# A change to a kernel

A Trainium2 kernel in raw Bass. Each change is traced through the code before it is run; then its result is given, and at the end why.

## The inputs

From the reference program:

~~~python
D_MODEL = 1024
BATCH = 1
SEQ = 512
DEPTH = 1
N_MEM = 256
A_HEADS = 4
A_HEAD_DIM = 64
A_V_DIM = 2 * A_HEAD_DIM
B_GROUPS = ((128, 1), (512, 4), (2048, 16))
B_HEADS_PER_GROUP = 4
B_HEAD_DIM = 128
C_HEADS = 4
C_HEAD_DIM = 128
N_BRANCHES = 3
BRANCH_WIDTH = 512
D_FF = -(-8 * D_MODEL // (3 * 256)) * 256
Q_BLOCK = 128
EPS = 1e-6
ALIBI_MAX_BIAS = 8.0
A_QK_COLS = A_HEADS * 2 * A_HEAD_DIM
A_V_COLS = A_HEADS * A_V_DIM
B_COLS = len(B_GROUPS) * B_HEADS_PER_GROUP * B_HEAD_DIM
C_Q_COLS = C_HEADS * C_HEAD_DIM
IN_SIZES = (A_QK_COLS, A_QK_COLS, A_V_COLS, B_COLS, B_COLS, B_COLS, C_Q_COLS)
D_IN = sum(IN_SIZES)
DEPTH_2 = 2
CHUNK = 64
D_MIX = D_MODEL
D_A = D_MIX // 2
D_B = D_MIX - D_A
HGRN_KDIM = 128
HGRN_HEADS = D_A // HGRN_KDIM
HGRN_VDIM = D_A // HGRN_HEADS
POOL_WINDOWS = (2, 4, 8, 16)
POOL_GROUPS = len(POOL_WINDOWS)
POOL_CH = D_B // POOL_GROUPS
D_IN_2 = 4 * D_A + D_B
D_FF_2 = ((8 * D_MODEL // 3) + 127) // 128 * 128
XA_HEADS = 4
def setup_inputs(seed=0):
    out = dict(first_inputs(seed))
    for name, value in second_inputs(seed + 1).items():
        if name != "x":
            out[name + "_2"] = value
    return out
def setup_inputs(seed=0):
    import zlib
    import numpy as np
    out = dict(_drawn_inputs(seed))
    spreads = {}
    factors = {'b_gate': 8.0,
     'a_q_norm': 4.396,
     'a_k_norm': 4.758,
     'a_lambda_k1': 8.0,
     'a_lambda_q2': 8.0,
     'a_subln': 4.902,
     'b_q_norm': 8.0,
     'b_k_norm': 8.0,
     'mem_norm': 8.0,
     'c_q_norm': 8.0,
     'c_k_norm': 8.0,
     'norm_ffn': 2.847,
     'xa_norm_2': 5.387,
     'mem_norm_2': 3.686,
     'ffn2_norm_2': 4.833}
    for name, (base, spread) in spreads.items():
        noise = np.random.default_rng([zlib.crc32(name.encode()), seed]).standard_normal(out[name].shape)
        drawn = base * np.exp(spread * noise) if base else spread * noise
        out[name] = __import__('jax').numpy.asarray(drawn.astype(out[name].dtype))
    for name, factor in factors.items():
        out[name] = (out[name] * factor).astype(out[name].dtype)
    return out
~~~

## The kernel

This version passes the check below. Parts that the changes do not touch are left out, as marked.

~~~python
import math
from contextlib import ExitStack
import numpy as np
import concourse.bass as bass
from concourse import mybir
P = 128
F32 = mybir.dt.float32
F32R = mybir.dt.float32r
U8 = mybir.dt.uint8
ACT = mybir.ActivationFunctionType
ALU = mybir.AluOpType
AX = mybir.AxisListType
T = 512
NT = T // P
D = 1024
DC = D // P
# ... lines 17 to 19 left out
NHEAD = 4
# ... lines 21 to 23 left out
BIAS_SLOTS = 4
# ... lines 25 to 29 left out
def column_plan():
    plan, at = {}, 0
# ... lines 32 to 38 left out
        plan[name] = (at, n)
        at += n
    return plan, at
COLS, NCOL = column_plan()
class Schedule:
# ... lines 44 to 46 left out
        self.njobs = 0
# ... lines 48 to 52 left out
    def step(self, kind, /, **a):
        if kind in ("refresh", "memfresh", "hsq"):
            a["sq"] = self.nsq % SQS
            a["sq_free"] = self.sq_reader.get(a["sq"])
            self.nsq += 1
            self.sq_reader[a["sq"]] = (("hsum", a["id"]) if kind == "hsq" else
                                       ("xs" if kind == "refresh" else "ms", (a["n"], a["m"])))
        if kind in ("refresh", "memfresh") and a["m"] == 0:
            a["ssum_free"] = self.last_sum
        if kind in ("rstd", "rstdm"):
            self.last_sum = ("sum", (kind, a["n"]))
        self.steps.append((kind, a))
    def unit(self, name, l, tiles):
        self.units.append((name, l, tiles))
    def job(self, tile0, nk, /, **a):
        j = self.njobs
        self.njobs += 1
        self.step("job", j=j, tile0=tile0, nk=nk, **a)
        norms, self.norms = self.norms, []
        for kind, n in norms:
            self.step(kind, n=n)
        self.step("evac", j=j, tile0=tile0, nk=nk, **a)
        self.flush()
# ... lines 76 to 82 stand in the diff
        for go in later:
            go()
    def defer(self, go):
        self.later.append(go)
def spread(work, slots):
    state = [0, 0]
    def fill():
        state[1] += 1
        upto = len(work) * min(state[1], slots) // slots
        while state[0] < upto:
            state[0] += 1
            work[state[0] - 1]()
    return fill
def build_schedule():
    s = Schedule()
    step, column = s.step, s.column
    step("setup")
# ... lines 100 to 107 stand in the diff
        s.defer(lambda: step("hnorm", id=id, src=src, gain=gain, ones=ones, n=n, dim=dim, sq=sq))
    def vturn(**a):
        s.defer(lambda: step("vturn", **a))
    needx = {k: [("xl", (0, k))] for k in range(DC)}
    for h in range(NHEAD):
# ... lines 113 to 119 stand in the diff
        j = column("w_gate", 0, 8 * n + m, rhs="x", n=T, evac="scale", dst=dst, free=list(free))
        step("gate", n=n, m=m, dst=dst, need=("evac", j))
    ntiles = 0
    def attend(tiles, work, after_pv=None):
        nonlocal ntiles
        kind = tiles[0]["kind"]
        ahead = 1 if kind in "AB" else 2
        before = ntiles - 1
        fill = spread(work, 20 if kind == "X" else 2 * len(tiles))
        def turn(a):
            step("turn", **a)
            fill()
            if a["t"] == NT - 1:
                step("pv", **a)
                if after_pv:
                    after_pv(a["h"])
        for k, a in enumerate(tiles):
# ... lines 137 to 153 stand in the diff
        if i < 2 * NHEAD * NT:
            kind, rest = ("A", i) if i < NHEAD * NT else ("B", i - NHEAD * NT)
            step("bias", kind=kind, i=i, h=rest // NT, t=rest % NT)
# ... lines 157 to 167 left out
    def b_jobs(h):
        out = []
        for g in range(3):
            for w, (c, gain) in enumerate((("Q", "b_q_norm"), ("K", "b_k_norm"))):
                def go(g=g, w=w, c=c, gain=gain):
                    dst = (f"B{c}{h % 2}", g)
                    free = [("score", b_tiles[h - 2][-1]["i"])] if h >= 2 else []
                    j = column("w_in", 0, 12 + 12 * w + 4 * g + h, rhs="x", n=T, evac="scale", dst=dst, free=free)
                    hnorm((f"B{c}{g}", h), dst, gain, "ones", T, P, [("evac", j)])
                out.append(go)
            def go(g=g):
                nv = 3 * h + g
                free = [("v", ("B", *divmod(nv - 2, 3)))] if nv >= 2 else [("v", ("A", 2 + nv))]
                j = column("w_in", 0, 36 + 4 * g + h, rhs="x", n=T, evac="scale", dst=("VT", nv % 2), free=free)
                vturn(id=("B", h, g), src=("VT", nv % 2), nt=NT, dst=(f"BV{h % 2}", g), need=("evac", j),
                      dfree=[("pv", b_tiles[h - 2][-1]["i"])] if h >= 2 else [])
# ... lines 184 to 187 left out
    a_tiles = [dict(kind="A", h=h, t=t, need=[("hn", ("AQ", h)), ("hn", ("AK", h))], need_v=[("v", ("A", h))])
               for h in range(NHEAD) for t in range(NT)]
# ... lines 190 to 201 left out
    for h in range(NHEAD):
        def go(h=h):
            j = column("w_in", 0, 48 + h, rhs="x", n=T, evac="scale", dst=("CQ", h))
            hnorm(("CQ", h), ("CQ", h), "c_q_norm", "ones", T, P, [("evac", j)])
        c_queries.append(go)
    for h in range(NHEAD):
        attend(b_tiles[h], b_jobs(h + 1) if h + 1 < NHEAD else c_queries)
# ... lines 209 to 215 stand in the diff
    norms, s.norms = s.norms, []
    branch(1, "OB", lambda m: ("GT", m % 2), False)
    s.norms = norms
    needm = {k: [("ml", (0, k))] for k in range(DC)}
    for h in range(NHEAD):
        j = column("w_mem_kv", 0, h, rhs="mem", n=NM, evac="scalem", dst=("CK", h), need=needm)
# ... lines 222 to 225 left out
        vturn(id=("C", h), src=("VT", h % 2), nt=NM // P, dst=("CV", h), need=("evac", j))
# ... lines 227 to 234 left out
        need = {k: [("ylo", k)] for k in range(DC)} if m == 0 else {}
        j = column("w_out", 0, m, rhs="y", n=T, evac="resid", m=m, c=1.0, need=need)
        step("refresh", n=norm, m=m, gain="norm_ffn", need=("evac", j))
    def ffn(w1, w3, w2, l, c, n, gain_next, back=False):
# ... lines 239 to 247 left out
        for m in range(DC):
            j = s.job(t1 + m * NF, NF, rhs="h", n=T, evac="back" if back else "resid", m=m, c=c, first=(m == 0), norm=n)
            step("refresh", n=n + 1, m=m, gain=gain_next, need=("x", m) if back else ("evac", j))
    ffn("w_ffn_gate", "w_ffn_up", "w_ffn_down", 0, 1.0, 1, "ffn1_norm_2_0", back=True)
    norm = 2
    for l in range(LAYERS):
        ffn("ffn1_w1_2", "ffn1_w3_2", "ffn1_w2_2", l, 0.5, norm, f"mix_norm_2_{l}")
        norm += 1
        s.norms.append(("rstd", norm))
# ... lines 257 to 265 stand in the diff
                            column("w_in_2", l, 4 * w + h, rhs="x", n=T, evac="scale", dst=(f"{c}{pr}", hh), need=needx)
                            needx = {}
                        else:
                            free = [("v", (l, h - 2))] if h >= 2 else []
                            j = column("w_in_2", l, 8 + h, rhs="x", n=T, evac="scale", dst=("HVT", hh), free=free)
                            vturn(id=(l, h), src=("HVT", hh), nt=NT, dst=(f"HV{pr}", hh), need=("evac", j))
                    out.append(go)
            return out
        def pool_job(g):
            column("w_in_2", l, 16 + g, rhs="x", n=T, evac="scale", dst=("U", 0))
            step("poolsum", l=l, g=g)
# ... lines 277 to 289 stand in the diff
                step("hsq", id=("H", l, h), src=(f"HO{pr}", hh), n=T, need=[("ho", (l, h))])
                sq = s.steps[-1][1]["sq"]
                return lambda: step("hnorm", id=("H", l, h), src=(f"HO{pr}", hh), gain=f"hgrn_norm_2_{l}:{h}",
                                    ones="ones", n=T, dim=P, sq=sq)
            def end(hh):
                h = 2 * pr + hh
                step("hgate", l=l, pr=pr, hh=hh)
                step("split", id=("M", l, h), src=(f"HO{pr}", hh), dst=("MIX", h), need=[("hgated", (l, h))])
            step("hout", l=l, pr=pr, hh=0)
# ... lines 299 to 348 stand in the diff
        queries = []
        for c in range(DC):
            def go(c=c):
                nonlocal needx
                column("xa_wq_2", l, c, rhs="x", n=T, evac="scale", dst=("XQ", c), need=needx)
                jq[c] = s.njobs - 1
                needx = {}
            queries.append(go)
        for go in queries[:4]:
# ... lines 358 to 373 left out
class Counts:
# ... lines 375 to 378 left out
    def mark(self, name, key, n=1):
        self.now[name] = self.now.get(name, 0) + n
        self.at[(name, key)] = self.now[name]
    def value(self, name, key):
        if self.known is None:
            return 1
        return self.known[(name, key)]
RAISES = {
# ... lines 387 to 389 left out
    "dve": ["setup", "xs", "xl", "rstd", "ms", "ml", "rstdm", "evac", "x", "hrec", "hn", "max", "nmax", "pn", "pvd",
            "olo", "y", "ylo", "fg", "fu", "fm", "fhh", "fhl", "fin", "hprep", "qkt", "lvd", "ho", "hgated",
# ... lines 392 to 404 stand in the diff
        def sig(name, key=None):
            counts.mark(name, key)
            last[engine_of[name]] = (sems[name], counts.now[name])
            return sems[name], 1
        def on(name, key=None):
            return sems[name], counts.value(name, key)
# ... lines 411 to 414 left out
        def fixed(name, shape, dt=F32):
# ... lines 416 to 422 left out
        X = fixed("x_res", [P, DC, T])
        xh_at = top[0]
        XH = fixed("x_hi", [P, DC, T], F32R)
        XL = fixed("x_lo", [P, DC, T], F32R)
# ... lines 427 to 430 left out
        cols = fixed("cols", [P, NCOL])
        ones = fixed("ones", [P, P])
        halves = fixed("halves", [P, P])
        ident = fixed("ident", [P, P])
        masks = fixed("masks", [P, 7, P], U8)
        poolrec = fixed("poolrec", [P, 4, 16])
        small = fixed("small", [P, 96])
        arena = top[0]
        def area(name, kb, shape, dt=F32):
# ... lines 440 to 446 stand in the diff
        BQ = [area(f"b_q{s}", o, [P, 3, T]) for s, o in ((0, 24), (1, 0))]
        BK = [area(f"b_k{s}", o + 6, [P, 3, T]) for s, o in ((0, 24), (1, 0))]
        BV = [area(f"b_v{s}", o + 12, [P, 3, T]) for s, o in ((0, 24), (1, 0))]
        OBH, OBL = (area(n, o, [P, NHEAD, T], F32R) for n, o in (("ob_hi", 42), ("ob_lo", 50)))
        BIAS = area("bias", 58, [P, BIAS_SLOTS, 768])
        CQ = area("c_q", 24, [P, NHEAD, T])
        CK = area("c_k", 32, [P, NHEAD, NM])
        CV = area("c_v", 36, [P, NHEAD, NM])
# ... lines 455 to 467 left out
        PT = area("probs_t", 78, [P, 6, T])
# ... lines 469 to 474 left out
        HQ = [area(f"h_q{s}", o, [P, 2, T]) for s, o in ((0, 0), (1, 42))]
        HF = [area(f"h_f{s}", o, [P, 2, T]) for s, o in ((0, 4), (1, 46))]
# ... lines 477 to 479 left out
        HG = [area(f"h_g{s}", o, [P, 2, T]) for s, o in ((0, 24), (1, 50))]
# ... lines 481 to 485 left out
        MIXH, MIXL = (area(n, o, [P, DC, T], F32R) for n, o in (("mix_hi", 62), ("mix_lo", 78)))
        UB = area("pool_u", 94, [P, 3, T])
# ... lines 488 to 494 stand in the diff
        XOH, XOL = (area(n, o, [P, DC, T], F32R) for n, o in (("xo_hi", 32), ("xo_lo", 48)))
        YH, YL = (area(n, o, [P, DC, T], F32R) for n, o in (("y_hi", 32), ("y_lo", 48)))
        bufs = {"AQ": AQ, "AK": AK, "AV": AV, "AO": AO, "VT": VT, "GT": GT, "Y": X, "CQ": CQ, "CK": CK, "CV": CV,
                "BQ0": BQ[0], "BQ1": BQ[1], "BK0": BK[0], "BK1": BK[1], "BV0": BV[0], "BV1": BV[1],
                "HQ0": HQ[0], "HQ1": HQ[1], "HF0": HF[0], "HF1": HF[1], "HG0": HG[0], "HG1": HG[1],
# ... lines 500 to 517 left out
        PS = ctx.enter_context(nc.psum_tensor("ps", [P, 8, T], F32))
        flat = PS[:, :, :].rearrange("p b n -> p (b n)")
        S = flat[:, 0:2 * T]
        TR = flat[:, 2 * T:4 * T]
        O = PS[:, 7, :]
        def bank(j):
            return PS[:, 4 + j % 3, :]
        def job_done(a):
            end = a["tile0"] + a["nk"]
            return on("unit_free", end // UT - 1) if end % UT == 0 else on("job_mid", a["j"])
        jobs = [a for k, a in SCHEDULE.steps if k == "job"]
        def probs(a):
# ... lines 530 to 532 left out
        kinds = {"A": 4, "B": 6, "C": 2, "X": 2}
        def out_key(a):
            return ("X", a["l"], 2 * a["h"]) if a["kind"] == "X" else (a["kind"], a["h"])
# ... lines 536 to 549 stand in the diff
                    load(i, c)
            assert NU % step
            for c in range(NU % step):
                load(NU // step, c)
            for m in range(DC):
                sp.wait_ge(*on("fin", m))
                sp.dma_start(dram["out"][:, m, :], X[:, m, :]).then_inc(sems["d_out"], 16)
            sp.wait_ge(sems["d_out"], 16 * DC)
# ... lines 558 to 585 left out
        def _(pe):
# ... lines 587 to 590 left out
            def three(out, hi, lo, xhi, xlo, start, stop):
                pe.matmul(out, hi, xhi, start=start, stop=False)
                pe.matmul(out, hi, xlo, start=False, stop=False)
                return pe.matmul(out, lo, xhi, start=False, stop=stop)
            def norm_sum(kind, norm):
# ... lines 596 to 598 left out
                wait_free("O")
                pe.matmul(O[:, 0:n], ones[:, :], SSUM[:, 0:n], start=True, stop=True)\
                    .then_inc(*sig("sum", (kind, norm)))
# ... lines 602 to 612 stand in the diff
                    xhi, xlo = parts[a["rhs"]]
                    n = a["n"]
                    out = bank(a["j"])[:, 0:n]
                    if a["j"] >= 3:
                        pe.wait_ge(*on("evac", a["j"] - 3))
                    for k in range(a["nk"]):
                        tile = a["tile0"] + k
# ... lines 620 to 632 stand in the diff
                            mm.then_inc(*sig("job_mid", a["j"]))
                elif kind == "hnorm":
                    pe.wait_ge(*on("hsq", a["id"]))
                    wait_free("O")
                    lhs = halves if a["ones"] == "halves" else ones
# ... lines 638 to 640 left out
                elif kind == "vturn":
# ... lines 642 to 644 left out
                    for t in range(a["nt"]):
                        mm = pe.transpose(TR[:, t * P:(t + 1) * P], src[:, t * P:(t + 1) * P], ident[:, :])
                    mm.then_inc(*sig("vt", a["id"]))
                    free["T0"] = ("v", a["id"])
                elif kind == "score":
                    i, h, t, what = a["i"], a["h"], a["t"], a["kind"]
                    if t == 0:
                        for key in a["need"]:
                            pe.wait_ge(*on(*key))
# ... lines 654 to 659 left out
                    if what == "A":
                        for c in range(2):
                            r = slice(64 * c, 64 * c + 64)
                            mm = pe.matmul(sc[:, c * T:(c + 1) * T], AQ[r, h, tt], AK[r, h, :], start=True, stop=True)
                    elif what == "B":
                        q, k = BQ[h % 2], BK[h % 2]
                        pe.matmul(sc[:, 0:T], q[:, 0, tt], k[:, 0, :], start=True, stop=True)
                        for g in (1, 2):
                            o = T + (g - 1) * P
                            mm = pe.matmul(sc[:, o:o + P], q[:, g, tt], k[:, g, tt], start=True, stop=True)
                    elif what == "C":
                        mm = pe.matmul(sc, CQ[:, h, tt], CK[:, h, :], start=True, stop=True)
                    else:
                        for c in range(2):
                            mm = pe.matmul(sc, XQ[:, 2 * h + c, tt], XK[:, 2 * h + c, :],
                                           start=(c == 0), stop=(c == 1))
                    mm.then_inc(*sig("score", i))
                    for b in slots:
                        free[f"S{b}"] = ("nmax", i) if what in "AB" else ("exp", i)
                elif kind == "turn":
# ... lines 680 to 682 left out
                    for c in range(kinds[a["kind"]]):
                        mm = pe.transpose(TR[:, c * P:(c + 1) * P], probs(a)[:, c * P:(c + 1) * P], ident[:, :])
                    mm.then_inc(*sig("turned", i))
# ... lines 686 to 688 left out
                elif kind == "pv":
                    i, h, what = a["i"], a["h"], a["kind"]
                    pe.wait_ge(*on("pt", i))
                    for key in a["need_v"]:
                        pe.wait_ge(*on(*key))
                    wait_free("O")
                    if what == "A":
                        for c in range(NT):
                            mm = pe.matmul(O, AV[:, h, c * P:(c + 1) * P], PT[:, c, :], start=(c == 0), stop=(c == NT - 1))
                    elif what == "B":
# ... lines 699 to 705 left out
                        for c in range(1, NT):
                            mm = pe.matmul(O, v[:, 0, c * P:(c + 1) * P], PT[:, c, :], start=False, stop=(c == NT - 1))
                    elif what == "C":
                        for c in range(2):
                            mm = pe.matmul(O, CV[:, h, c * P:(c + 1) * P], PT[:, c, :], start=(c == 0), stop=(c == 1))
                    else:
                        for c in range(2):
                            mm = pe.matmul(O, XV[:, 2 * h, c * P:(c + 1) * P], PT[:, c, :], start=(c == 0), stop=(c == 1))
                        mm.then_inc(*sig("pv", (i, 0)))
                        wait_free("T1")
                        for c in range(2):
                            mm = pe.matmul(TR[:, T:2 * T], XV[:, 2 * h + 1, c * P:(c + 1) * P], PT[:, c, :],
# ... lines 718 to 721 left out
                elif kind == "ffn":
# ... lines 723 to 725 left out
                    def gate_up(i):
                        for jj in range(2):
                            for w, (name, first) in enumerate((("fg", fg0), ("fu", fu0))):
# ... lines 729 to 732 left out
                                for k in range(DC):
# ... lines 734 to 737 left out
                                    mm = three(PS[:, c, :], whi[r][:, cc], wlo[r][:, cc], XH[:, k, :], XL[:, k, :],
# ... lines 739 to 749 left out
                elif kind == "level":
                    l, pr, li = a["l"], a["pr"], a["li"]
                    slots, out = (("S0", "S1"), S) if li % 2 == 0 else (("T0", "T1"), TR)
                    pe.wait_ge(*on("hprep", (l, pr)) if li == 0 else on("qkt", (l, pr, li)))
                    wait_free(*slots)
                    q, k = (HQ[pr], HK) if li == 0 else (QT, KT)
                    for hh in range(2):
                        o = hh * T
                        if 1 <= li <= 7:
                            size = 1 << (li - 1)
                            for c in range(NT):
                                def second(ap):
                                    return ap.rearrange("p (b two h) -> p b two h", two=2, h=size)[:, :, 1, :]
                                mm = pe.matmul(second(out[:, o + c * P:o + (c + 1) * P]), k[:, hh, c * P:(c + 1) * P],
# ... lines 764 to 771 left out
                        for sc, t0, t1, at in pairs:
                            w = (t1 - t0) * P
                            mm = pe.matmul(out[:, o + at * P:o + at * P + w], k[:, hh, sc * P:(sc + 1) * P],
                                           q[:, hh, t0 * P:t1 * P], start=True, stop=True)
                    mm.then_inc(*sig("lev", (l, pr, li)))
                    for slot in slots:
                        free[slot] = ("lvd", (l, pr, li))
                elif kind == "hout":
# ... lines 780 to 789 left out
                    for t, group in enumerate(terms):
                        for x, (sc, w) in enumerate(group):
                            mm = pe.matmul(O[:, t * P:(t + 1) * P], v[:, sc * P:(sc + 1) * P], w, start=(x == 0),
                                           stop=(x == len(group) - 1))
                    mm.then_inc(*sig("ho_mm", (l, 2 * pr + hh)))
                    free["O"] = ("ho", (l, 2 * pr + hh))
                elif kind == "pool":
                    l, g = a["l"], a["g"]
                    pe.wait_ge(*on("ptmp", (l, g)))
                    pe.wait_ge(sems["d_poolw"], 16 * (l + 1))
                    wait_free("O")
                    pe.matmul(O, PW[:, g, :], UB[:, pool_slot(g), :], start=True, stop=True).then_inc(*sig("pool_mm", (l, g)))
                    free["O"] = ("pooled", (l, g))
        @block.scalar
        def _(act):
            def copy(out, in_, scale=1.0):
                return act.activation(out, in_, ACT.Copy, scale=scale)
            def root(n):
                act.wait_ge(*on("sum", ("rstd", n)))
                act.activation(RSTD[:, :], O, ACT.Sqrt, bias=EPS, scale=1.0 / D).then_inc(*sig("sd", n))
# ... lines 810 to 818 stand in the diff
                    act.activation(small[:, 12:20], small[:, 12:20], ACT.Exp).then_inc(*sig("lb_exp"))
# ... lines 820 to 827 stand in the diff
                        act.wait_ge(*on(*a["sq_free"]))
                    act.activation(SQ[:, a["sq"], :], X[:, m, :], ACT.Square).then_inc(*sig("sq", (n, m)))
                    if a["gain"] != "final_norm_2":
                        copy(XH[:, m, :], X[:, m, :], col(a["gain"], m)).then_inc(*sig("xh", (n, m)))
# ... lines 832 to 837 stand in the diff
                        for x in range(2):
                            act.dma_start(MRAW2[x][:, :, :], dram["mem1"][:, 4 * x:4 * x + 4, :])\
                                .then_inc(sems["d_mem"], 16)
# ... lines 841 to 846 stand in the diff
                    copy(hi[:, m, :], raw_m, col(a["gain"], m)).then_inc(*sig("mh", (n, m)))
                elif kind == "rstd":
                    root(a["n"])
                elif kind == "rstdm":
                    act.wait_ge(*on("sum", (kind, a["n"])))
                    act.activation(RSTDM[:, :], O[:, 0:NM], ACT.Sqrt, bias=EPS, scale=1.0 / D).then_inc(*sig("msd", a["n"]))
                elif kind == "hsq":
                    for key in a["need"]:
                        act.wait_ge(*on(*key))
# ... lines 856 to 865 left out
                elif kind == "vturn":
                    act.wait_ge(*on("vt", a["id"]))
                    for key in a.get("dfree", []):
                        act.wait_ge(*on(*key))
                    copy(buf(a["dst"]), TR[:, 0:a["nt"] * P]).then_inc(*sig("v", a["id"]))
                elif kind == "gate":
                    act.wait_ge(*on(*a["need"]))
                    act.activation(buf(a["dst"]), buf(a["dst"]), ACT.Sigmoid,
                                   bias=col("b_gate", 8 * a["n"] + a["m"])).then_inc(*sig("gate", (a["n"], a["m"])))
                elif kind == "bias":
                    i, w = a["i"], T if a["kind"] == "A" else 768
                    if i >= BIAS_SLOTS:
                        act.wait_ge(*on("nmax", i - BIAS_SLOTS))
                    act.dma_start(BIAS[:, i % BIAS_SLOTS, 0:w], dram["bias" + a["kind"]][a["h"], :, a["t"]])\
                        .then_inc(d_bias[i % BIAS_SLOTS], 16)
                elif kind == "score":
# ... lines 882 to 889 left out
                    elif what == "B":
                        p = probs(a)[:, 0:768]
                        act.activation(p, p, ACT.Exp, bias=nmx[:, 0:1], accum_out=tot[:, 0:1]).then_inc(*sig("exp", i))
                    else:
                        act.wait_ge(*on("turned", a.get("before", i - SPS)))
# ... lines 895 to 897 left out
                elif kind == "turn":
                    i, t, nk = a["i"], a["t"], kinds[a["kind"]]
# ... lines 900 to 902 left out
                    copy(PT[:, 0:nk, t * P:(t + 1) * P],
                         TR[:, 0:nk * P].rearrange("p (c q) -> p c q", c=nk)).then_inc(*sig("pt", i))
                elif kind == "pv":
                    i, h, what = a["i"], a["h"], a["kind"]
                    if what == "X":
# ... lines 908 to 910 left out
                        copy(XOH[:, 2 * h + 1, :], TR[:, T:2 * T]).then_inc(*sig("ohi", ("X", a["l"], 2 * h + 1)))
# ... lines 912 to 914 left out
                elif kind == "split":
                    for key in a["need"]:
                        act.wait_ge(*on(*key))
                    hi = (OAH if a["dst"][0] == "OA" else MIXH)[:, a["dst"][1], :]
                    copy(hi, buf(a["src"])).then_inc(*sig("ohi", a["id"]))
                elif kind == "evac" and a["evac"] == "branch" and a["b"] == 2:
                    act.wait_ge(*on("y", (2, a["m"])))
                    copy(YH[:, a["m"], :], X[:, a["m"], :]).then_inc(*sig("yhi", a["m"]))
                elif kind == "reload":
                    act.wait_ge(*on("ylo", DC - 1))
                    act.wait_ge(*own("act"))
                    act.dma_start(X[:, :, :], dram["x"]).then_inc(sems["d_reload"], 16)
# ... lines 927 to 940 left out
                elif kind == "poolload":
                    act.wait_ge(*on(*a["after"]))
                    act.dma_start(PW[:, :, :], dram["pool_w"][:, a["l"]]).then_inc(sems["d_poolw"], 16)
                elif kind == "hprep":
                    l, pr = a["l"], a["pr"]
                    act.wait_ge(*on(*a["need"]))
                    if pr:
                        act.wait_ge(*on("lvd", (l, 0, 9)))
# ... lines 949 to 954 stand in the diff
            def after_own():
                if "dve" in last:
                    dve.wait_ge(*own("dve"))
            def rstd(n):
                dve.wait_ge(*on("sd", n))
# ... lines 960 to 967 stand in the diff
                    for name, c in (("a_q_norm", 64 ** -0.5), ("b_q_norm", P ** -0.5), ("c_q_norm", P ** -0.5),
                                    ("a_subln", 1.0 - LAMBDA_INIT)):
                        dve.tensor_scalar(col(name), col(name), c, None, ALU.mult).then_inc(*sig("setup", name))
                    l0, l1 = (cols[:, COLS[f"lb_logits_2_{l}"][0]:COLS[f"lb_logits_2_{l}"][0] + 4] for l in range(2))
                    mx, e0, e1, tot = small[:, 8:12], small[:, 12:16], small[:, 16:20], small[:, 20:24]
                    dve.tensor_tensor(mx, l0, l1, ALU.max).then_inc(*sig("setup", "lbm"))
                    after_own()
                    dve.tensor_tensor(e0, l0, mx, ALU.subtract).then_inc(*sig("setup", "lbd0"))
                    dve.tensor_tensor(e1, l1, mx, ALU.subtract).then_inc(*sig("setup", "lbd"))
                    dve.wait_ge(*on("lb_exp"))
                    dve.tensor_tensor(tot, e0, e1, ALU.add).then_inc(*sig("setup", "lbs"))
                    after_own()
                    dve.reciprocal(small[:, 24:28], tot).then_inc(*sig("setup", "lbr"))
                    after_own()
                    dve.memset(small[:, 28:32], 0.0).then_inc(*sig("setup", "lb0"))
                    dve.memset(small[:, 32:36], 1.0).then_inc(*sig("setup", "lb0n"))
                    dve.tensor_tensor(small[:, 36:40], e1, small[:, 24:28], ALU.mult).then_inc(*sig("setup", "lb1"))
                    dve.tensor_tensor(small[:, 40:44], e0, small[:, 24:28], ALU.mult).then_inc(*sig("setup", "lb1n"))
# ... lines 986 to 991 stand in the diff
                    w = NM if mem else T
                    sq = SQ[:, a["sq"], 0:w]
# ... lines 994 to 1002 left out
                    if a["gain"] != "final_norm_2":
                        src, hi, lo = mem_tensors(n, m) if mem else (X[:, m, :], XH, XL)
                        dve.wait_ge(*on("mh" if mem else "xh", (n, m)))
                        dve.scalar_tensor_tensor(lo[:, m, :], src, col(a["gain"], m),
                                                 hi[:, m, :].bitcast(F32), ALU.mult, ALU.subtract)\
# ... lines 1008 to 1013 left out
                elif kind == "evac":
                    out = bank(a["j"])[:, 0:a["n"]]
                    m = a.get("m")
                    for key in a.get("free", []):
                        dve.wait_ge(*on(*key))
# ... lines 1019 to 1023 left out
                    elif a["evac"] == "resid":
                        if a["rhs"] == "y" and m == 0:
                            dve.wait_ge(sems["d_reload"], 16)
                        dve.scalar_tensor_tensor(X[:, m, :], out, a["c"], X[:, m, :], ALU.mult, ALU.add)\
                            .then_inc(*sig("evac", a["j"]))
                    elif a["evac"] == "back":
                        dve.tensor_tensor(FG[:, :], out, X[:, m, :], ALU.add).then_inc(*sig("evac", a["j"]))
# ... lines 1031 to 1038 left out
                            dve.tensor_tensor(y, out, y, ALU.mult).then_inc(*sig("evac", a["j"]))
                        else:
                            g = buf(a["gate"])
                            dve.tensor_tensor(g, out, g, ALU.mult).then_inc(*sig("evac", a["j"]))
# ... lines 1043 to 1079 left out
                    dve.tensor_scalar(nmx[:, 0:n], mx[:, 0:n], -(256 ** -0.5) if what == "X" else -1.0, None,
                                      ALU.mult).then_inc(*sig("nmax", i))
# ... lines 1082 to 1226 left out
                    dve.tensor_copy(HO[a["pr"]][:, a["hh"], :], O).then_inc(*sig("ho", (a["l"], h)))
# ... lines 1228 to 1231 left out
                    dve.tensor_tensor(HO[a["pr"]][:, a["hh"], :], HO[a["pr"]][:, a["hh"], :], HG[a["pr"]][:, a["hh"], :], ALU.mult)\
# ... lines 1233 to 1283 left out
        rest = np.broadcast_to(np.concatenate([g1, g2], 1)[:, None, :], (P, NT, 2 * P))
# ... lines 1285 to 1288 left out
    masks = []
    for li in range(7):
# ... lines 1291 to 1303 left out
    for u, (name, l, tiles) in enumerate(SCHEDULE.units):
# ... lines 1305 to 1333 left out
        dram = {k: nc.dram_tensor(f"in_{k}", a.shape, mybir.dt.from_np(a.dtype), kind="ExternalInput").ap()
                for k, a in arrays.items()}
# ... lines 1336 to 1342 left out
~~~

## The check

Each version is built for the chip and then run in the instruction-level simulator with its race detector on. The run must end, and the outputs must be finite and agree with the reference within bounds. A version can fail by a data race, a semaphore race, a deadlock, NaN or inf, wrong values, a read of memory that it has not written, or a refusal by the build. The simulator fills memory that was never written with NaN and refuses most reads of bytes that still belong to an earlier tile.

## Change 1, to the kernel above

~~~diff
--- before.py
+++ after.py
@@ -76,7 +76,7 @@
         return j
     def column(self, name, l, column, /, **a):
         t0 = len(self.units) * UT
-        self.unit(name, l, [(k, column) for k in range(DC)])
+        self.unit(name, l, [(k, column) for k in a.get("rows", range(DC))])
         return self.job(t0, DC, **a)
     def flush(self):
         later, self.later = self.later, []
@@ -100,8 +100,6 @@
     for m in range(DC):
         step("refresh", n=0, m=m, gain="norm_mix")
     s.norms.append(("rstd", 0))
-    for i in range(BIAS_SLOTS):
-        step("bias", kind="A", i=i, h=0, t=i)
     def hnorm(id, src, gain, ones, n, dim, need):
         step("hsq", id=id, src=src, n=n, need=need)
         sq = s.steps[-1][1]["sq"]
@@ -113,7 +111,12 @@
         for w, (c, g) in enumerate((("Q", "a_q_norm"), ("K", "a_k_norm"))):
             j = column("w_in", 0, 4 * w + h, rhs="x", n=T, evac="scale", dst=("A" + c, h), need=needx)
             needx = {}
+            if j == 0:
+                step("consts")
             hnorm(("A" + c, h), ("A" + c, h), g, "halves", T, 64, [("evac", j)])
+        if h == 0:
+            for i in range(BIAS_SLOTS):
+                step("bias", kind="A", i=i, h=0, t=i)
         j = column("w_in", 0, 8 + h, rhs="x", n=T, evac="scale", dst=("VT", h % 2), free=[("v", ("A", h - 2))] if h >= 2 else [])
         vturn(id=("A", h), src=("VT", h % 2), nt=NT, dst=("AV", h), need=("evac", j))
     def gate_chunk(n, m, dst, free=()):
@@ -137,17 +140,20 @@
             a["i"] = ntiles
             if k < SPS and before >= 0:
                 a["before"] = before
-            if k >= ahead:
-                step("probs", **tiles[k - ahead])
+            if ahead == 2 and k >= 2:
+                step("probs", **tiles[k - 2])
             step("score", **a)
+            if ahead == 1:
+                step("probs", **a)
             if kind in "AB":
                 bias(ntiles + BIAS_SLOTS)
             fill()
             if k >= ahead:
                 turn(tiles[k - ahead])
             ntiles += 1
-        for a in tiles[-ahead:]:
-            step("probs", **a)
+        if ahead == 2:
+            for a in tiles[-2:]:
+                step("probs", **a)
         for a in tiles[-ahead:]:
             turn(a)
     def bias(i):
@@ -209,7 +215,7 @@
         s.flush()
     def memory(n, which, gain):
         return ([lambda: step("memload", n=n, which=which, after=("evac", s.njobs - 1))]
-                + [lambda m=m: step("memfresh", n=n, m=m, gain=gain) for m in range(DC)]
+                + [lambda m=m: step("memfresh", n=n, m=m, gain=gain, after=("evac", s.njobs - 1)) for m in range(DC)]
                 + [lambda: s.norms.append(("rstdm", n))])
     for go in memory(0, 0, "mem_norm"):
         go()
@@ -257,9 +263,10 @@
         needx = {k: [("xl", (norm, k))] for k in range(DC)}
         def pair_jobs(pr):
             out = []
-            for hh in range(2):
-                h = 2 * pr + hh
-                for w, c in enumerate(("HQ", "HF", None, "HG")):
+            for ws, hhs in (((0, 1), (0, 1)), ((2,), (0, 1)), ((3,), (0, 1))):
+                for hh, w in [(hh, w) for hh in hhs for w in ws]:
+                    h = 2 * pr + hh
+                    c = ("HQ", "HF", None, "HG")[w]
                     def go(h=h, hh=hh, w=w, c=c):
                         nonlocal needx
                         if c:
@@ -277,13 +284,14 @@
         def pool_rest(g):
             step("pool", l=l, g=g)
             step("split", id=("M", l, 4 + g), src=("U", 1), dst=("MIX", 4 + g), need=[("pooled", (l, g))])
-        def levels(pr, work):
-            step("hprep", l=l, pr=pr, need=("evac", s.njobs - 1))
-            fill = spread(work, 10)
+        def levels(pr, plan):
             for li in range(10):
                 step("level", l=l, pr=pr, li=li)
-                fill()
+                for go in plan[li]:
+                    go()
             s.flush()
+        def hprep(pr, j):
+            step("hprep", l=l, pr=pr, need=("evac", j))
         def heads_out(pr):
             def norm_of(hh):
                 h = 2 * pr + hh
@@ -299,50 +307,60 @@
             first = norm_of(0)
             step("hout", l=l, pr=pr, hh=1)
             second = norm_of(1)
-            return [first, lambda: end(0), second, lambda: end(1)]
+            return first, lambda: end(0), second, lambda: end(1)
         step("poolload", l=l, after=("evac", s.njobs - 1))
-        rests = [w for g in range(4) for w in (lambda g=g: pool_job(g), lambda g=g: pool_rest(g))]
-        for go, other in zip(pair_jobs(0), rests):
+        first_pair = pair_jobs(0)
+        for go in first_pair[:4]:
             go()
-            other()
-        s.flush()
-        levels(0, pair_jobs(1))
-        rest = heads_out(0)
-        first, second = memory(1 + l, 1, f"mem_norm_2_{l}"), []
-        rest[0]()
-        rest[1]()
+        hprep(0, s.njobs - 1)
+        for go in first_pair[4:]:
+            go()
+        step("hsilu", l=l, pr=0, need=("evac", s.njobs - 1))
+        second_pair = pair_jobs(1)
+        levels(0, [[second_pair[0]], [second_pair[1]], [second_pair[2]], [second_pair[3]],
+                   [lambda: pool_job(0)], [second_pair[4], lambda: pool_rest(0)], [lambda: pool_job(1)],
+                   [second_pair[5], lambda: pool_rest(1)], [lambda: pool_job(2)],
+                   [lambda: pool_rest(2), lambda: pool_job(3)]])
+        hprep(1, s.njobs - 1)
+        first_sum, first_end, second_sum, second_end = heads_out(0)
+        pool_rest(3)
+        memload, *memparts, memsum = memory(1 + l, 1, f"mem_norm_2_{l}")
+        memload()
+        second_pair[6]()
+        first_sum()
+        second_pair[7]()
+        second_sum()
         jk = []
         needm = {k: [("ml", (1 + l, k))] for k in range(DC)}
+        kv = []
         for c in range(DC):
             def go(c=c):
                 nonlocal needm
                 jk.append(column("xa_wkv_2", l, c, rhs="mem2", n=NM, evac="scalem", dst=("XK", c), need=needm))
                 needm = {}
-            second.append(go)
+            kv.append(go)
         for c in range(DC):
             def go(c=c):
                 free = [("v", ("X", l, c - 2))] if c >= 2 else []
                 j = column("xa_wkv_2", l, 8 + c, rhs="mem2", n=NM, evac="scalem", dst=("VT", c % 2), free=free)
                 vturn(id=("X", l, c), src=("VT", c % 2), nt=NM // P, dst=("XV", c), need=("evac", j))
-            second.append(go)
-        first[0]()
-        rest[2]()
-        rest[3]()
-        for go in first[1:]:
-            go()
-        levels(1, second[:14])
-        rest = heads_out(1)
-        second[14]()
-        rest[0]()
-        rest[1]()
-        second[15]()
-        rest[2]()
-        rest[3]()
+            kv.append(go)
+        levels(1, [memparts[:4], memparts[4:] + [memsum], kv[0:2] + [first_end], kv[2:4] + [second_end],
+                   [lambda: step("hsilu", l=l, pr=1, need=("hn", ("H", l, 1)))] + kv[4:6],
+                   kv[6:7], kv[7:9], kv[9:10], kv[10:12], kv[12:13]])
+        first_sum, first_end, second_sum, second_end = heads_out(1)
+        kv[13]()
+        first_sum()
+        first_end()
+        kv[14]()
+        second_sum()
+        second_end()
+        kv[15]()
         s.flush()
         norm += 1
         for m in range(DC):
             need = {k: [("olo", ("M", l, k))] for k in range(DC)} if m == 0 else {}
-            j = column("w_out_2", l, m, rhs="mix", n=T, evac="resid", m=m, c=1.0, need=need)
+            j = column("w_out_2", l, m, rows=(4, 5, 6, 7, 0, 1, 2, 3), rhs="mix", n=T, evac="resid", m=m, c=1.0, need=need)
             step("refresh", n=norm, m=m, gain=f"xa_norm_2_{l}", need=("evac", j))
         s.norms.append(("rstd", norm))
         needx, jq = {k: [("xl", (norm, k))] for k in range(DC)}, {}
@@ -392,13 +410,14 @@
             "pooled", "ptmp"],
     "pool": ["unit_hi", "unit_ready"],
 }
-DMAS = ["d_x", "d_consts", "d_mem", "d_reload", "d_poolw", "d_out"]
+DMAS = ["d_cols", "d_consts", "d_mem", "d_reload", "d_poolw", "d_out"]
 def program(nc, dram, counts):
     ctx = ExitStack()
     with ctx:
         sems = {n: ctx.enter_context(nc.semaphore(n)) for ns in RAISES.values() for n in ns}
         sems.update({n: ctx.enter_context(nc.semaphore(n)) for n in DMAS})
         d_bias = [ctx.enter_context(nc.semaphore(f"d_bias{k}")) for k in range(BIAS_SLOTS)]
+        d_x = [ctx.enter_context(nc.semaphore(f"d_x{m}")) for m in range(DC)]
         raw_landed = [ctx.enter_context(nc.semaphore(f"raw_landed{k}")) for k in range(RAW)]
         engine_of = {n: e for e, ns in RAISES.items() for n in ns}
         last = {}
@@ -440,7 +459,7 @@
             size = int(np.prod(shape[1:])) * 4
             assert arena + kb * KB + size <= nc.sbuf_usable_end, (name, kb, size, nc.sbuf_usable_end - arena)
             return nc.alloc_sbuf_tensor_at(name, shape, dt, offset=arena + int(kb * KB))
-        masks_f = area("masks_f", 0, [P, 7, P])
+        masks_f = area("masks_f", 98, [P, 7, P])
         AQ, AK, AV = (area(n, o, [P, NHEAD, T]) for n, o in (("a_q", 0), ("a_k", 8), ("a_v", 16)))
         AO = area("a_out", 42, [P, NHEAD, T])
         OAH, OAL = (area(n, o, [P, NHEAD, T], F32R) for n, o in (("oa_hi", 0), ("oa_lo", 8)))
@@ -488,7 +507,7 @@
         HSD = area("h_sd", 100, [P, T])
         HREC = [area(f"h_rec{s}", o, [P, T]) for s, o in ((0, 4), (1, 46))]
         HO = [area(f"h_o{s}", o, [P, 2, T]) for s, o in ((0, 0), (1, 42))]
-        PW = area("pool_w_sb", 38, [P, 4, P])
+        PW = area("pool_w_sb", 68, [P, 4, P])
         XQ = area("x_q", 8, [P, DC, T])
         XK = area("x_k", 0, [P, DC, NM])
         XV = area("x_v", 24, [P, DC, NM])
@@ -536,14 +555,17 @@
         block = ctx.enter_context(nc.Block())
         @block.sync
         def _(sp):
-            sp.dma_start(X[:, :, :], dram["x"]).then_inc(sems["d_x"], 16)
             step = RAW * RING
             def load(i, c):
                 if not (isinstance(i, int) and i * step + c < RAW):
                     sp.wait_ge(sems["unit_ready"], i * step + (c - RAW + 1))
                 src = dram["weights"][bass.ds(i * step + c, 1)].rearrange("a p n -> (a p) n")
                 sp.dma_start(raw[c % RAW][:, :], src).then_inc(raw_landed[c % RAW], 16)
-            for c in range(step):
+            for m in range(DC):
+                sp.dma_start(X[:, m, :], dram["x"][:, m, :]).then_inc(d_x[m], 16)
+                if m == 3:
+                    load(0, 0)
+            for c in range(1, step):
                 load(0, c)
             with sp.Fori(1, NU // step) as i:
                 for c in range(step):
@@ -602,11 +624,13 @@
                 free["O"] = ("msd" if mem else "sd", norm)
             for kind, a in SCHEDULE.steps:
                 if kind == "setup":
-                    pe.wait_ge(sems["d_consts"], 96)
+                    pe.wait_ge(sems["d_cols"], 32)
                     pe.wait_ge(*on("setup", "prod"))
                     pe.matmul(O[:, 0:2], ones[0:64, :], small[0:64, 0:2], start=True, stop=True)\
                         .then_inc(*sig("lam_mm"))
                     free["O"] = ("lam_exp", None)
+                elif kind == "consts":
+                    pe.wait_ge(sems["d_consts"], 64)
                 elif kind in ("rstd", "rstdm"):
                     norm_sum(kind, a["n"])
                 elif kind == "job":
@@ -620,13 +644,14 @@
                         c = tile % UT
                         if c == 0 or k == 0:
                             pe.wait_ge(sems["unit_ready"], tile // UT + 1)
-                        for key in a.get("need", {}).get(k, []):
+                        for key in a.get("need", {}).get(a["rows"][k] if "rows" in a else k, []):
                             pe.wait_ge(*on(*key))
                         if a.get("first"):
                             pe.wait_ge(sems["fhl"], counts.value("fhl", ("base", a["norm"])) + k + 1)
+                        kk = a["rows"][k] if "rows" in a else k
                         hi = whi[tile // UT % RING][:, c * P:(c + 1) * P]
                         lo = wlo[tile // UT % RING][:, c * P:(c + 1) * P]
-                        mm = three(out, hi, lo, xhi[:, k, 0:n], xlo[:, k, 0:n], k == 0, k == a["nk"] - 1)
+                        mm = three(out, hi, lo, xhi[:, kk, 0:n], xlo[:, kk, 0:n], k == 0, k == a["nk"] - 1)
                         if c == UT - 1:
                             mm.then_inc(*sig("unit_free", tile // UT))
                         elif k == a["nk"] - 1:
@@ -810,9 +835,10 @@
             sd_reader = [None]
             for kind, a in SCHEDULE.steps:
                 if kind == "setup":
-                    for t, name in ((cols, "cols"), (ones, "ones"), (halves, "halves"), (ident, "ident"),
-                                    (masks_f, "masks"), (poolrec, "poolrec")):
-                        act.dma_start(t[tuple([slice(None)] * len(t.shape))], dram[name]).then_inc(sems["d_consts"], 16)
+                    for t, name, landed in ((cols, "cols", "d_cols"), (ones, "ones", "d_cols"),
+                                            (halves, "halves", "d_consts"), (ident, "ident", "d_consts"),
+                                            (poolrec, "poolrec", "d_consts"), (masks_f, "masks", "d_consts")):
+                        act.dma_start(t[tuple([slice(None)] * len(t.shape))], dram[name]).then_inc(sems[landed], 16)
                     act.wait_ge(*on("lam_mm"))
                     act.activation(small[:, 2:4], O[:, 0:2], ACT.Exp).then_inc(*sig("lam_exp"))
                     act.wait_ge(*on("setup", "lbd"))
@@ -820,8 +846,8 @@
                 elif kind == "refresh":
                     n, m = a["n"], a["m"]
                     if n == 0:
-                        act.wait_ge(sems["d_x"], 16)
-                        act.wait_ge(sems["d_consts"], 96)
+                        act.wait_ge(d_x[m], 16)
+                        act.wait_ge(sems["d_cols"], 32)
                     else:
                         act.wait_ge(*on(*a["need"]))
                     if a["sq_free"]:
@@ -832,6 +858,8 @@
                 elif kind == "memload":
                     if a["after"]:
                         act.wait_ge(*on(*a["after"]))
+                    if a["n"]:
+                        act.wait_ge(*on("olo", ("M", a["n"] - 1, DC - 1)))
                     if a["n"] == 0:
                         act.dma_start(MRAW[:, :, :], dram["mem0"]).then_inc(sems["d_mem"], 16)
                     else:
@@ -841,6 +869,8 @@
                 elif kind == "memfresh":
                     n, m = a["n"], a["m"]
                     act.wait_ge(sems["d_mem"], 16 * (2 * n + 1))
+                    if n and m == 0:
+                        act.wait_ge(*on(*a["after"]))
                     raw_m, hi, _ = mem_tensors(n, m)
                     act.wait_ge(*on(*a["sq_free"]))
                     act.activation(SQ[:, a["sq"], 0:NM], raw_m, ACT.Square).then_inc(*sig("msq", (n, m)))
@@ -949,6 +979,9 @@
                     act.activation(HK[:, :, :], HF[pr][:, :, :], ACT.Sigmoid, scale=-1.0).then_inc(*sig("sigm", (l, pr, 0)))
                     act.wait_ge(*own("act"))
                     act.activation(HF[pr][:, :, :], HF[pr][:, :, :], ACT.Sigmoid).then_inc(*sig("sigm", (l, pr, 1)))
+                elif kind == "hsilu":
+                    l, pr = a["l"], a["pr"]
+                    act.wait_ge(*on(*a["need"]))
                     act.activation(HG[pr][:, :, :], HG[pr][:, :, :], ACT.Silu).then_inc(*sig("hgs", (l, pr)))
         @block.vector
         def _(dve):
@@ -960,8 +993,7 @@
                 dve.reciprocal(RSTD[:, :], RSTD[:, :]).then_inc(*sig("rstd", n))
             for kind, a in SCHEDULE.steps:
                 if kind == "setup":
-                    dve.wait_ge(sems["d_consts"], 96)
-                    dve.tensor_copy(masks[:, :, :], masks_f[:, :, :]).then_inc(*sig("setup", "masks"))
+                    dve.wait_ge(sems["d_cols"], 32)
                     la = COLS["lambdas"][0]
                     dve.tensor_tensor(small[0:64, 0:2], cols[0:64, la:la + 4:2], cols[0:64, la + 1:la + 4:2],
                                       ALU.mult).then_inc(*sig("setup", "prod"))
@@ -986,6 +1018,9 @@
                     dve.wait_ge(*on("lam_exp"))
                     dve.scalar_tensor_tensor(LAM, small[:, 2:3], LAMBDA_INIT, small[:, 3:4], ALU.add, ALU.subtract)\
                         .then_inc(*sig("setup", "lam"))
+                elif kind == "consts":
+                    dve.wait_ge(sems["d_consts"], 64)
+                    dve.tensor_copy(masks[:, :, :], masks_f[:, :, :]).then_inc(*sig("setup", "masks"))
                 elif kind in ("refresh", "memfresh"):
                     n, m = a["n"], a["m"]
                     mem = kind == "memfresh"
~~~

### Trace

1. The diff, in order.
- `column`: unit tiles may follow `rows`.
- `bias` steps 0..3 move after the A head 0 Q/K jobs. A `consts` step follows job 0.
- `attend`: for A and B, `probs` directly follows its own `score`.
- `memfresh` gains `after`.
- `pair_jobs` order becomes HQ/HF for both heads, then V, then HG.
- `hprep` and `hsilu` are split, and `levels` takes a ten-entry plan.
- `heads_out` returns four callables. The pool, memory and kv jobs are reordered, and `w_out_2` takes rows 4..7, 0..3.
- `d_x` becomes eight semaphores and `d_cols` is added.
- `masks_f` moves 0 -> 98 KB, `PW` moves 38 -> 68 KB.
- SP loads X by chunk. PE, ACT and DVE waits follow the new semaphores. `memload` and `memfresh` gain waits.

2. Are the constant counts right? Two DMAs (cols, ones) raise `d_cols` to 32. Four (halves, ident, poolrec, masks) raise `d_consts` to 64. PE setup needs `ones` and small, covered by 32 and by `on("setup", "prod")`. The first use of `halves` is the deferred `hnorm`, queued after `consts`, where PE waits for 64. DVE waits for 64 before reading `masks_f`. These close on the full multiples of 16 that the Trainium skill's page on DMA requires.

3. `masks_f`: 7*128*4 = 3584 bytes, 98 to 101.5 KB. Job 0 now writes AQ at 0 before the mask copy, so the old place would clash; the new one does not touch AQ. `UB` (94..100) and `HSD` (100..102) overlap it but are the second stage's tensors. The phase-one areas in left-out lines could overlap; this cannot be decided from the printed code.

4. X chunks: each `d_x[m]` gets one increment of 16, and refresh m waits for `d_x[m], 16`. SP issues `load(0, 0)` once, after m = 3, then `range(1, step)`; slot 0 is neither skipped nor doubled. Closed.

5. `attend`, A and B. For k = 0: score 0, probs 0. For k = 1: score 1, probs 1, turn 0. At the end: turn of the last tile. DVE's probs i can wait for exp i, and ACT's exp i needs only nmax i and older turns, all earlier in the schedule. Every tile gets one `probs`. For C and X, `ahead == 2` leaves k-2 and the two tail tiles. No cycle appears.

6. `rows` for `w_out_2`: k = 0 uses tile (4, m), waits for `need[4]` = olo ("M", l, 4), and multiplies `xhi[:, 4]`. k = 4 uses row 0. k = 7 uses row 3. `start` stays on k == 0 and `stop` on k == 7, so one PSUM group covers each output. Closed.

7. `PW` at 68..70 KB is `MIXH[:, 3, :]` (62 + 2*3). Head 3 belongs to pair 1, whose split comes after `levels(1)`. The last reader of `PW` is `pool_rest(3)`, before `levels(1)`. ACT's `memload` waits for olo ("M", l, 7), which follows `pooled` for group 3, so PE's read is over before ACT reaches that split. Closed.

8. `memload` asks for olo ("M", n-1, 7). With n = 1 + l this is id ("M", l, 7), produced by `pool_rest(3)`, which is traced before `memload()`. No forward wait. `memfresh` m = 0 waits for the evacuation of the latest job, `second_pair[7]`, also earlier.

9. `levels(0, ...)`: pool and second-pair jobs. Pair 1 writes HQ1 at 42, HF1 at 46 and HG1 at 50, clear of pair 0. `hprep(1)` waits for `lvd (l, 0, 9)` before overwriting the shared `HK`. The plan lists have ten entries each, for li 0..9.

10. `levels(1, ...)`: are pair 0's outputs finished before their bytes are reused? The printed areas are `HO = [area(f"h_o{s}", o, [P, 2, T]) for s, o in ((0, 0), (1, 42))]` and `XK = area("x_k", 0, [P, DC, NM])`. HO0 head 0 is 0..2 KB, head 1 is 2..4 KB. Each XK column is 256*4 = 1 KB: column 0 is 0..1, column 1 is 1..2, column 2 is 2..3, column 3 is 3..4 KB.

11. The old order called `rest[0]` to `rest[3]`, thus `end(0)` and `end(1)`, before `levels(1, second[:14])`. The kv evacuations therefore came after both hgate and split. The new order calls `first_sum` and `second_sum` before `levels(1)` but leaves the ends inside it.

12. By hand:
- li = 0: memparts 0..3.
- li = 1: memparts 4..7 and the memory sum.
- li = 2: `kv[0:2] + [first_end]`. `kv[0]` is `column("xa_wkv_2", l, 0, ..., dst=("XK", 0))`; its evac is a DVE write to 0..1 KB. `kv[1]` fills 1..2 KB. Only then does `first_end` trace `hgate` hh = 0.

13. `hgate` is `dve.tensor_tensor(HO[...], HO[...], HG[...], ALU.mult)`. For pr = 0, hh = 0 it reads bytes 0..2 KB, which now hold the memory keys of columns 0 and 1. The product goes back to the same bytes, and `split` copies it to MIX 0. The normalised head 0 output is lost.

14. Does li = 3 repeat it? `kv[2:4] + [second_end]` writes 2..4 KB and then gates head 1 from them. Yes, MIX 1 is lost likewise. XK columns 0..3 are also left multiplied by HG0, and PE later reads `XK[:, 2 * h + c, :]` for X heads 0 and 1.

15. Could a race be reported instead? The evac write and hgate read are both DVE work in the traced order, and the earlier `hn` on HO0 is DVE work too, with `after_own()` waits between them. ACT's `hsq` read precedes `hn` through `hsq`, the PE sum and the sqrt. ACT's split read of head 0 waits for `hgated`, and kv[2:4] touch head 1 only. No unordered pair shows here. The tensors are fixed-offset allocations whose bytes have been written, so nothing is read unwritten.

16. Is the damage finite and visible? The keys are finite projections. MIX heads 0 and 1 enter all eight `w_out_2` columns, in each layer, and half of the X keys are scaled by a gate. An attention output built that way cannot agree within the bounds.

17. Weighing: step 13 holds on every schedule, since it is program order on one engine. The phase-one overlap with `masks_f` stays only possible. Forecast: the run ends, with finite but wrong outputs.

Verdict before the run: it gives wrong values (chance of passing: 4 in 100).

### Result

The version read memory that it had not written, or went out of bounds.

~~~text
RuntimeError: Attempt to read data for sbuf tensor h_o0_137 (id: 94) accessed memory that's potentially conflicting with
  - x_k_141 (line 461, 
~~~

## Trying a fix

Steps 12 to 14 found this. The refused read is of `h_o0_137` (id: 94), `HO[0]` in `hgate`; the conflicting owner is `x_k_141`, to which the cut line 461 belongs. Both ends must precede the first `XK` evacuation; other `end` calls already precede theirs.

~~~diff
--- before.py
+++ after.py
@@ -346,5 +346,5 @@
                 vturn(id=("X", l, c), src=("VT", c % 2), nt=NM // P, dst=("XV", c), need=("evac", j))
             kv.append(go)
-        levels(1, [memparts[:4], memparts[4:] + [memsum], kv[0:2] + [first_end], kv[2:4] + [second_end],
+        levels(1, [memparts[:4], memparts[4:] + [memsum], [first_end, second_end] + kv[0:2], kv[2:4],
                    [lambda: step("hsilu", l=l, pr=1, need=("hn", ("H", l, 1)))] + kv[4:6],
                    kv[6:7], kv[7:9], kv[9:10], kv[10:12], kv[12:13]])
~~~

Both gates and splits now precede `kv[0]` in DVE order, so `HO[0]` is read before `XK` owns 0 to 4 KB. ACT's copy is covered if the DVE half of `split` waits for `ohi`, which is likely but left out. The plan keeps ten entries, every job and its order. The remaining risk is a hidden clash of `MRAW2`, the memory parts or `masks_f` with left-out areas; a pass is more likely than not. Chance of passing: 77 in 100.

The patched version passed the check.

The pass confirms that gating both heads before the key evacuations removes the refused read and brings no reported race; the version was not run on a chip. It cures the fault. "Both ends must precede the first `XK` evacuation" is too strong: `HO[0]` head 1 is at 2 to 4 KB, so by the byte ranges `second_end` need only precede `kv[2]`; that placement was not run. The printed part of the message names the two tensors and not the reading step; that the read is the one in `hgate` follows from the order in the code. The `ohi` wait was a guess at left-out lines, marked likely.

## Why change 1 failed

The rule that decides is the check's own: most reads of bytes now owned by another tensor are refused, this DVE read among them.

Before the change, `rest[1]()` and `rest[3]()` gated and split both heads ahead of `first[1:]` and `levels(1, second[:14])`. ACT's split copies came before its later `mh` copies, and the key evacuations followed on DVE.

A chip would be harmed (not run): the Trainium skill's page on TensorE calls the DVE queue strict FIFO, so the evacuation precedes the gate and the head outputs are lost.

The trace in hindsight. Steps 10 to 14 reached the real cause with correct byte arithmetic. The wrong step is 15: "The tensors are fixed-offset allocations whose bytes have been written, so nothing is read unwritten." It assumed that only never-written bytes are refused. The check also refuses most reads of bytes that hold another tensor's data, and fixed offsets exempt nothing. The overlap from step 10 and the write through `XK` from step 12 were enough to predict the refused read before the run.

The forecast in step 17 and the verdict inherit the error: the run does not end with wrong values, because the simulator stops at the read. The lost outputs of steps 13, 14 and 16 describe what a chip would compute (not run). The possible `masks_f` overlap left open in step 3 stands unchanged in the patched version, which passed the check, so it did not fail there.

To carry over. When a change moves the last reads of a buffer past jobs that write an overlapping fixed area, compare byte ranges and write order under each name; in this checker most reads through the old name, as the DVE read here, are refused before any wrong value reaches an output.
